# A change to a kernel

A Trainium2 kernel in raw Bass. Each change is traced through the code before it is run; then its result is given, and at the end why.

## The inputs

From the reference program:

~~~python
D_MODEL = 1024
BATCH = 1
SEQ = 256
DEPTH = 2
GRID_W = 64
CTX_LEN = 256
N_MIXERS = 2
POOL_WINDOWS = (2, 4, 8, 16)
POOL_GROUP = D_MODEL // len(POOL_WINDOWS)
DN_HEADS = 8
DN_DK = D_MODEL // DN_HEADS
DN_DV = D_MODEL // DN_HEADS
DN_CONV = 5
DN_CHUNK = 64
DN_HK = DN_HEADS * DN_DK
DN_HV = DN_HEADS * DN_DV
DN_PROJ = 2 * DN_HK + 2 * DN_HV + 4 * DN_HEADS
N_GROUPS = 4
EXPERTS_PER_GROUP = 4
N_EXPERTS = N_GROUPS * EXPERTS_PER_GROUP
TOP_K = 2
D_EXPERT = D_MODEL // 4
DEEPNORM_ALPHA = (2.0 * DEPTH) ** 0.25
DEEPNORM_BETA = (8.0 * DEPTH) ** -0.25
LN_EPS = 1e-5
N_POOL_LAYERS = (DEPTH + 1) // 2
N_DN_LAYERS = DEPTH // 2
kernel_name = "hybrid_pool_deltanet_moe_prefix_dit"
~~~

The reference program's inputs, by name, type and shape:

~~~text
x: float32 [1, 256, 1024]
c: float32 [1, 1024]
ctx: float32 [1, 256, 1024]
c_ctx: float32 [1024]
w_mod: float32 [2, 1024, 6144]
b_mod: float32 [2, 6144]
ln_g: float32 [2, 2, 1024]
ln_b: float32 [2, 2, 1024]
pool_w: float32 [1, 4, 256, 256]
pool_scale: float32 [1, 1024]
dn_w_in: float32 [1, 1024, 4128]
dn_conv: float32 [1, 5, 3072]
dn_a_log: float32 [1, 2, 8]
dn_dt_bias: float32 [1, 2, 8]
dn_norm: float32 [1, 128]
dn_w_out: float32 [1, 1024, 1024]
w_router: float32 [1024, 16]
b_router: float32 [16]
w_gate: float32 [2, 16, 1024, 256]
w_up: float32 [2, 16, 1024, 256]
w_down: float32 [2, 16, 256, 1024]
~~~

## The kernel

This version passes the check below. Parts that the changes do not touch are left out, as marked.

~~~python
import math
from contextlib import ExitStack
import concourse.bass as bass
from concourse import mybir
F32 = mybir.dt.float32
I32 = mybir.dt.int32
U32 = mybir.dt.uint32
ALU = mybir.AluOpType
ACT = mybir.ActivationFunctionType
AXX = mybir.AxisListType.X
P = 128
D = 1024
KD = D // P
SEQ = 256
CTX = 256
GRID_W = 64
DEPTH = 2
HALF = P // 2
MT = SEQ // HALF
XT = SEQ // P
N_GROUPS = 4
PER_GROUP = 4
N_EXPERTS = N_GROUPS * PER_GROUP
FE = D // 4
FC = FE // P
TILE = 64
TILES = 36
PAD = 8 * MT * P
EXPERT_SLOTS = 4
MAX_TILES = MT * P // TILE
WINDOWS = (2, 4, 8, 16)
NW = len(WINDOWS)
PG = D // NW
HEADS = 8
TAPS = 5
ALPHA = (2.0 * DEPTH) ** 0.25
LN_EPS = 1e-5
L2_EPS = 1e-6
BANK = 512
NCH = 6 * D // BANK
QUAD = 4
NQ = NCH // QUAD
SLOTS = 6
COL = P // QUAD
SHIFT1, SCALE1, GATE1, SHIFT2, SCALE2, GATE2 = range(6)
CONV_ROWS = TAPS * 3 * D // P
C_IDENT, C_ONES, C_UPPER, C_UPPER_IN, C_LOWER_IN, C_IOTA = 0, 3, 4, 5, 6, 7
C_NEG_F, C_NEG_B = 11, 12
C_LEVEL_F, C_LEVEL_B = 13, 20
C_SEL_MIX, C_SEL_LAT = 1, 2
C_SLOT = 27
N_CONST = 28
EARLY = 3 * P
LEVELS = 7
def declare(nc, ctx):
    class Names:
        pass
    m = Names()
    def sb(name, shape, dt=F32):
        return ctx.enter_context(nc.sbuf_tensor(name, shape, dt))
    m.const = sb("const", [P, N_CONST * P])
    m.x = sb("x_rows", [P, MT, D])
    m.h = sb("h_rows", [P, MT, D])
    m.hT = sb("h_cols", [P, KD, MT * P])
    m.mod = sb("modulation", [P, 6 * D])
    m.sums = sb("mod_sums", [P, 2, BANK])
    m.c_cols = sb("c_cols", [P, KD, COL])
    m.ln = sb("ln_vectors", [P, 2, D])
    m.ring = sb("weight_ring", [P, 6, 2048])
    m.arena = sb("arena", [P, 14336])
    m.c_rows = sb("c_rows", [2 * KD, P])
    m.c_silu = sb("c_silu", [2 * KD, P])
    m.small = sb("small", [P, 768])
    m.meta = sb("tile_counts", [P, 2 * N_EXPERTS + 1], I32)
    m.token_of = sb("token_of_slot", [TILE, TILES], U32)
    m.place_of = sb("place_of_slot", [P, TILES], U32)
    m.row_now = sb("row_now", [TILE, 2], U32)
    m.place_now = sb("place_now", [P, 2], U32)
    m.ps = ctx.enter_context(nc.psum_tensor("banks", [P, 8, BANK], F32))
    return m
def columns(m):
    class Names:
        pass
    v = Names()
    c = m.const
    v.ident = c[:, C_IDENT * P:(C_IDENT + 1) * P]
    v.spread = [c[:, i * P:(i + 1) * P] for i in (C_SEL_MIX, C_SEL_LAT)]
    v.ones = c[:, C_ONES * P:(C_ONES + 1) * P]
    v.upper = c[:, C_UPPER * P:(C_UPPER + 1) * P]
    v.upper_in = c[:, C_UPPER_IN * P:(C_UPPER_IN + 1) * P]
    v.lower_in = c[:, C_LOWER_IN * P:(C_LOWER_IN + 1) * P]
    a = m.arena
    v.pool_m = a[:, 0:8192].rearrange("p (w t n) -> p w t n", w=NW, t=MT)
    v.pool_w = a[:, 8192:10240].rearrange("p (w c n) -> p w c n", w=NW, c=PG // P)
    v.tmp = a[:, 10240:12288].rearrange("p (b n) -> p b n", b=2)
    v.pool_scale = a[:, 12288:13312]
    w = 3 * 2048
    v.rows_in = [a[0:TILE, w + u * D:w + (u + 1) * D] for u in range(2)]
    v.rows_flat = a[0:TILE, w + 2048:w + 3072]
    v.rows = v.rows_flat.rearrange("p (n k) -> p k n", k=KD)
    v.slots_T = a[:, w + 3072:w + 3584].rearrange("p (k n) -> p k n", k=KD)
    w += 3584 + 928
    v.silu = a[:, w:w + P]
    v.hid_rows = a[:, w + P:w + 2 * P]
    v.hidden = a[:, w + 2 * P:w + 3 * P].rearrange("p (f n) -> p f n", f=FC)
    v.y_tile = [a[:, w + 384 + u * BANK:w + 384 + (u + 1) * BANK] for u in range(2)]
    v.back = a[:, 0:8192].rearrange("p (t c n) -> p t c n", t=MT, c=2)
    r = 12288
    v.logits_T = a[0:N_EXPERTS, r:r + 512]
    v.lo_hot = a[:, r + 512:r + 1024].rearrange("p (j n) -> p j n", n=TILE)
    v.hi_hot = a[:, 10240:10240 + 288].rearrange("p (j n) -> p j n", n=TILES)
    v.dest = a[:, 10240 + 288:10240 + 352]
    v.masked = a[:, 10240 + 352:10240 + 416]
    r += 128
    v.over = a[0:N_EXPERTS, r + 1408:r + 1416]
    v.expert_tiles = a[0:N_EXPERTS, r + 1416:r + 1417]
    v.tiles_wide = a[0:N_EXPERTS, r + 1424:r + 1552]
    v.place = a[:, r + 1552:r + 1560]
    v.place_bits = a[:, r + 1664:r + 1664 + 24 + TILES + 4].bitcast(U32)
    v.place_parts = a[:, r + 1584:r + 1600]
    v.beaten = a[:, r + 1608:r + 1800]
    v.row_id = c[:, C_SLOT * P + TILE:C_SLOT * P + TILE + 2 * MT].rearrange("p (c t) -> p c t", c=2)
    v.half_id = c[:, C_SLOT * P + TILE + 2 * MT:C_SLOT * P + TILE + 2 * MT + 1]
    s = m.small
    v.w_router = s[:, 0:128].rearrange("p (k e) -> p k e", k=KD)
    v.b_router = s[:, 128:144]
    v.scores = s[:, 144:208]
    v.sel = s[:, 208:272]
    v.pairs = s[:, 272:368]
    v.combine = s[:, 368:432]
    v.hot = s[:, 432:496]
# ... lines 132 to 143 left out
class Layer:
    def __init__(self, n, tiles, x_tiles):
        self.n, self.tiles, self.x_tiles = n, tiles, x_tiles
        self.tag = f"moe{n}_"
        self.h_base = n * MT
        self.turn_base = 2 * n * MT
def build(nc, in_x, in_c, in_ctx, in_c_ctx, in_w_mod, in_b_mod,
# ... lines 151 to 154 left out
    with ExitStack() as ctx:
# ... lines 156 to 158 left out
        def s(name):
            if name not in sems:
                sems[name] = ctx.enter_context(nc.semaphore(name))
            return sems[name]
        L0 = Layer(0, MT, tuple(range(MT)))
        L1 = Layer(1, XT, (0, 2))
        LN_BASE = {"ln0a_": 0, "ln0b_": MT, "ln1a_": 2 * MT, "ln1b_": 2 * MT + XT}
        H_BASE = {"ln0a_": 0, "ln1a_": MT}
        block = ctx.enter_context(nc.Block())
        def mod_vec(which):
            return m.mod[:, which * D:(which + 1) * D]
        def mod_slot(n):
            return n % SLOTS if n < 5 * KD else 4 + n % 2
        def mod_loaded(n):
            slot = mod_slot(n)
            return f"mod_w{slot}", 16 * sum(1 for i in range(n + 1) if mod_slot(i) == slot)
        def mod_before(n):
            return max((i for i in range(n) if mod_slot(i) == mod_slot(n)), default=None)
        def sp_mod_bias(sp, q):
            layer, part = divmod(q, NQ)
            if q < 2:
                sp.wait_ge(s("sums_clear"), 1)
            else:
                sp.wait_ge(s("mod_spread"), QUAD * (q - 1))
            row = in_b_mod[layer].rearrange("(q j n) -> q j n", q=NQ, j=QUAD)
            for j in range(QUAD):
                sp.dma_start(m.sums[j * COL:j * COL + 2, q % 2, :], row[part, j].partition_broadcast(2)
                             ).then_inc(s(f"mod_b{q % 2}"), 16)
        def sp_mod(sp, q, k0=0, k1=KD):
            layer, part = divmod(q, NQ)
            src = in_w_mod[layer].rearrange("(k p) n -> k p n", p=P)
            for k in range(k0, k1):
                n = KD * q + k
                if mod_before(n) is not None:
                    sp.wait_ge(s("mod_mm"), mod_before(n) + 1)
                sp.dma_start(m.ring[:, mod_slot(n), :], src[k][:, part * QUAD * BANK:(part + 1) * QUAD * BANK]
                             ).then_inc(s(mod_loaded(n)[0]), 16)
                if k == 0:
                    sp_mod_bias(sp, q)
        def pe_mod(pe, q, k):
            n = KD * q + k
            if k == 0 and q > 0:
                pe.wait_ge(s("mod_summed"), q)
            pe.wait_ge(s(mod_loaded(n)[0]), mod_loaded(n)[1])
            w = m.ring[:, mod_slot(n), :].rearrange("p (j n) -> p j n", j=QUAD)
            for j in range(QUAD):
                mm = pe.matmul(m.ps[j * COL:(j + 1) * COL, 0, :], m.c_cols[:, k, :], w[:, j, :],
                               start=(k == 0), stop=(k == KD - 1))
            mm.then_inc(s("mod_mm"), 1)
        def pe_mod_spread(pe, q, which):
            pe.wait_ge(s("mod_summed"), q + 1)
            for j in range(QUAD):
                n = QUAD * q + j
                if n >= 2:
                    pe.wait_ge(s("mod_ready"), n - 1)
                rows = slice(j * COL, j * COL + 2)
                pe.matmul(m.ps[:, 1 + j % 2, :], v.spread[which][rows, :], m.sums[rows, q % 2, :], start=True, stop=True
                          ).then_inc(s("mod_spread"), 1)
        def dve_mod(dve, q):
            dve.wait_ge(s("mod_mm"), KD * (q + 1))
            dve.wait_ge(s(f"mod_b{q % 2}"), 16 * QUAD * (q // 2 + 1))
            dve.tensor_tensor(m.sums[:, q % 2, :], m.ps[:, 0, :], m.sums[:, q % 2, :], ALU.add).then_inc(s("mod_summed"), 1)
        def act_mod(act, q):
            for j in range(QUAD):
                n = QUAD * (q % NQ) + j
                act.wait_ge(s("mod_spread"), QUAD * q + j + 1)
                act.copy(m.mod[:, n * BANK:(n + 1) * BANK], m.ps[:, 1 + j % 2, :]).then_inc(s("mod_ready"), 1)
# ... lines 226 to 255 left out
        def dve_modulate(dve, tag, n, xt, ht, which):
            c = LN_BASE[tag] + n
            dve.wait_ge(s("ln_x"), c + 1)
            h = m.h[:, ht, :]
            hc = H_BASE[tag] + n
            dve.scalar_tensor_tensor(out=h, in0=mod_vec(which[1]), scalar=1.0, in1=m.x[:, xt, :],
                                     op0=ALU.add, op1=ALU.mult).then_inc(s("ln_h_scaled"), 1)
            dve.wait_ge(s("ln_h_scaled"), hc + 1)
            dve.tensor_tensor(h, h, mod_vec(which[0]), ALU.add).then_inc(s("ln_h"), 1)
        def act_norm(act, tag, n, xt):
            b = n % 2
            c = LN_BASE[tag] + n
            act.wait_ge(s("ln_var"), c + 1)
            act.activation(v.std[:, b:b + 1], v.mean_var[:, b, 1:2], ACT.Sqrt, bias=v.eps).then_inc(s("ln_std"), 1)
            act.wait_ge(s("ln_centre"), c + 1)
            act.activation(v.tmp[:, b, :], m.x[:, xt, :], ACT.Identity, bias=v.shift_ln[:, b:b + 1],
                           scale=v.rstd[:, b:b + 1]).then_inc(s("ln_normed"), 1)
# ... lines 273 to 285 left out
        def sp_expert(sp, L, e, slot):
            n = L.n * N_EXPERTS + e
            for a, w in ((0, w_gate_flat), (1, w_up_flat)):
                sp.dma_start(gate_up_flat[slot][:, a, :], w[bass.ds(n * D, D), :].rearrange("(p k) f -> p (k f)", p=P)
                             ).then_inc(s(f"expert_w{slot}"), 16)
            sp.dma_start(expert_down[slot], w_down_flat[bass.ds(n * FE, FE), :].rearrange("(c p) n -> p c n", p=P)
                         ).then_inc(s(f"expert_w{slot}"), 16)
        def expert_count(eng, e):
            nt = eng.value_load(m.meta[0:1, bass.ds(e, 1)], min_val=1, max_val=MAX_TILES)
            tb = eng.value_load(m.meta[0:1, bass.ds(e + N_EXPERTS, 1)], min_val=0, max_val=32)
            return nt, tb
        def tile_total(eng):
            return eng.value_load(m.meta[0:1, 2 * N_EXPERTS:2 * N_EXPERTS + 1], min_val=N_EXPERTS, max_val=32)
        def sp_moe_first(sp, L):
            for slot in range(2):
                sp_expert(sp, L, slot, slot)
        def sp_moe(sp, L):
            sp.wait_ge(s("h_stored"), 16 * (L.h_base + L.tiles))
            sp.wait_ge(s("router_mm"), 5 * L.n + 1)
            sp_expert(sp, L, 3, 3)
            sp.wait_ge(s("router_meta"), L.n + 1)
            with sp.Fori(0, N_EXPERTS // EXPERT_SLOTS - 1) as g:
                for slot in range(EXPERT_SLOTS):
                    e = EXPERT_SLOTS * g + slot
                    nt, tb = expert_count(sp, e)
                    sp.wait_ge(s(L.tag + "down"), tb + nt)
                    sp_expert(sp, L, e + EXPERT_SLOTS, slot)
        def pe_router(pe, L, beside=lambda: None):
            t_ = L.tag
            for n in range(2 * L.tiles):
                t, half = divmod(n, 2)
                if half == 0:
                    pe.wait_ge(s("ln_h"), L.h_base + t + 1)
                if n >= 2:
                    pe.wait_ge(s("router_hT"), L.turn_base + n - 1)
# ... lines 321 to 323 left out
                mm.then_inc(s("router_turned"), 1)
            pe.wait_ge(s("router_hT"), L.turn_base + 2 * L.tiles)
            pe.wait_ge(s("small_loads"), 32)
            for k in range(KD):
                mm = pe.matmul(m.ps[0:N_EXPERTS, 4, 0:L.tiles * P], v.w_router[:, k, :],
                               m.hT[:, k, 0:L.tiles * P], start=(k == 0), stop=(k == KD - 1))
            mm.then_inc(s("router_mm"), 1)
            pe.wait_ge(s("router_logits_T"), L.n + 1)
            for t in range(L.tiles):
                mm = pe.transpose(m.ps[:, 5, t * N_EXPERTS:(t + 1) * N_EXPERTS], v.logits_T[:, t * P:(t + 1) * P],
                                  v.ident[0:N_EXPERTS, 0:N_EXPERTS])
            mm.then_inc(s("router_mm"), 1)
            beside()
            T, E = L.tiles, N_EXPERTS
# ... lines 338 to 352 left out
            for j in range(2 * T):
                for h in range(2):
                    mm = pe.matmul(m.ps[h * TILE:(h + 1) * TILE, 5, 0:TILES], v.lo_hot[:, j, :], v.hi_hot[:, j, :],
                                   start=(j == 0), stop=(j == 2 * T - 1))
            mm.then_inc(s("router_mm"), 1)
        def act_router(act, L):
            t_ = L.tag
            for n in range(2 * L.tiles):
                t, half = divmod(n, 2)
                act.wait_ge(s("router_turned"), L.turn_base + n + 1)
                act.copy(m.hT[:, 4 * half:4 * half + 4, t * P:(t + 1) * P],
                         m.ps[:, 6 + n % 2, :].rearrange("p (k n) -> p k n", k=4)).then_inc(s("router_hT"), 1)
            act.wait_ge(s("router_mm"), 5 * L.n + 1)
            act.copy(v.logits_T[:, 0:L.tiles * P], m.ps[0:N_EXPERTS, 4, 0:L.tiles * P]).then_inc(s("router_logits_T"), 1)
            act.wait_ge(s("router_mm"), 5 * L.n + 2)
            act.activation(v.scores[:, 0:L.tiles * N_EXPERTS], m.ps[:, 5, 0:L.tiles * N_EXPERTS],
                           ACT.Sigmoid).then_inc(s("router_scores"), 1)
        route_steps = [0]
        def dve_router(dve, L):
            t_ = L.tag
            T, E, G, Q = L.tiles, N_EXPERTS, N_GROUPS, PER_GROUP
            def did(ins):
                route_steps[0] += 1
                ins.then_inc(s("route_step"), 1)
                return route_steps[0]
            def need(n):
                dve.wait_ge(s("route_step"), n)
# ... lines 380 to 385 left out
            need(did(dve.tensor_tensor(sel.rearrange("p (t e) -> p t e", t=T), scores.rearrange("p (t e) -> p t e", t=T),
                                       v.b_router.unsqueeze(1).to_broadcast([P, T, E]), ALU.add)))
            pairs = v.pairs[:, 0:T * G * 6].rearrange("p (a q) -> p a q", q=6)
            at = 0
            for d in range(1, Q):
                n = did(dve.tensor_tensor(pairs[:, :, at:at + Q - d], by_group[:, :, 0:Q - d], by_group[:, :, d:Q], ALU.add))
                at += Q - d
            gsum = v.group_sum[:, 0:T * G]
            gsum3 = gsum.rearrange("p (t g) -> p t g", t=T)
# ... lines 395 to 399 left out
            def compare(d):
                did(dve.tensor_tensor(beaten[:, :, d:Q, d - 1], by_group[:, :, 0:Q - d], by_group[:, :, d:Q], ALU.is_ge))
                return did(dve.tensor_tensor(beaten[:, :, 0:Q - d, 3 - d], by_group[:, :, 0:Q - d], by_group[:, :, d:Q], ALU.is_lt))
            need(n)
            n = did(dve.tensor_reduce(gsum, pairs, AXX, ALU.max))
            compare(1)
            need(n)
# ... lines 407 to 427 left out
            dve.wait_ge(s("router_mm"), 5 * L.n + 3)
            need(did(dve.tensor_scalar(v.over, v.const_iota[0:E, TILE - 1:8 * TILE:TILE], m.ps[0:E, 5, T * E:T * E + 1], None,
                                       ALU.is_lt)))
            need(did(dve.tensor_reduce(v.expert_tiles, v.over, AXX, ALU.add)))
# ... lines 432 to 439 left out
            need(did(dve.tensor_copy(m.meta[:, :], m.ps[:, 4, T * E:T * E + 2 * E + 1])))
            need(did(dve.tensor_scalar(odd, total, 1, None, ALU.bitwise_and)))
            did(dve.tensor_tensor(total, total, odd, ALU.add))
            need(did(dve.tensor_tensor(m.meta[:, E - 1:E], m.meta[:, E - 1:E], odd, ALU.add)))
            dve.sem_inc(s("router_meta"), 1)
            dest = v.dest[:, 0:T * E]
            dest3 = dest.rearrange("p (t e) -> p t e", t=T)
            need(did(dve.tensor_scalar(dest, m.ps[:, 4, 0:T * E], 1.0, None, ALU.add)))
            need(did(dve.scalar_tensor_tensor(
                out=dest3, in0=m.ps[:, 4, T * E + E:T * E + 2 * E].unsqueeze(1).to_broadcast([P, T, E]), scalar=float(TILE),
                in1=dest3, op0=ALU.mult, op1=ALU.add)))
            need(did(dve.tensor_tensor(dest, dest, hot, ALU.mult)))
            place = v.place[:, 0:2 * T]
            did(dve.tensor_reduce(place[:, T:2 * T], dest3, AXX, ALU.max))
            need(did(dve.tensor_reduce(place[:, 0:T], dest3, AXX, ALU.add)))
            need(did(dve.tensor_tensor(place[:, 0:T], place[:, 0:T], place[:, T:2 * T], ALU.subtract)))
            slot_of = v.place_bits[:, 16:16 + 2 * T]
            need(did(dve.tensor_scalar(slot_of, place, -1.0, None, ALU.add)))
            hi, lo = v.place_bits[:, 0:2 * T], v.place_bits[:, 8:8 + 2 * T]
            did(dve.tensor_scalar(hi, slot_of, 6, None, ALU.logical_shift_right))
            need(did(dve.tensor_scalar(lo, slot_of, TILE - 1, None, ALU.bitwise_and)))
            hi_f, lo_f = v.place_parts[:, 0:2 * T], v.place_parts[:, 8:8 + 2 * T]
            did(dve.tensor_copy(hi_f, hi))
            need(did(dve.tensor_copy(lo_f, lo)))
            lo_hot, hi_hot = v.lo_hot[:, 0:2 * T, :], v.hi_hot[:, 0:2 * T, :]
            n = did(dve.scalar_tensor_tensor(
                out=hi_hot, in0=v.const_iota[:, 0:TILES].unsqueeze(1).to_broadcast([P, 2 * T, TILES]), scalar=-1.0,
                in1=hi_f.unsqueeze(2).to_broadcast([P, 2 * T, TILES]), op0=ALU.add, op1=ALU.is_equal))
            did(dve.scalar_tensor_tensor(
                out=lo_hot, in0=v.const_iota[:, 0:TILE].unsqueeze(1).to_broadcast([P, 2 * T, TILE]), scalar=-1.0,
                in1=lo_f.unsqueeze(2).to_broadcast([P, 2 * T, TILE]), op0=ALU.add, op1=ALU.is_equal))
            need(n)
            for c in range(2):
                ids = hi_hot[:, c * T:(c + 1) * T, :]
                n = did(dve.tensor_tensor(ids, ids, v.row_id[:, c, 0:T].unsqueeze(2).to_broadcast([P, T, TILES]), ALU.mult))
            need(n)
            dve.sem_inc(s("router_places"), 1)
            for c in range(2):
                masked = v.masked[:, 0:T * E].rearrange("p (t e) -> p t e", t=T)
                need(did(dve.tensor_tensor(masked, dest3, place[:, c * T:(c + 1) * T].unsqueeze(2).to_broadcast([P, T, E]),
                                           ALU.is_equal)))
                need(did(dve.tensor_tensor(masked, masked, comb3, ALU.mult)))
                ins = dve.tensor_reduce(v.weights[:, c, 0:T], masked, AXX, ALU.add)
                if c == 0:
                    need(did(ins))
                    dve.wait_ge(s("router_mm"), 5 * L.n + 5)
                    table = v.place_bits[0:TILE, 24:24 + TILES]
                    need(did(dve.tensor_scalar(table, m.ps[0:TILE, 5, 0:TILES], float(PAD), None, ALU.add)))
                    dve.tensor_scalar(m.row_now[:, :], table[:, 0:2], MT * P - 1, None, ALU.bitwise_and
                                      ).then_inc(s("router_table"), 1)
                    dve.tensor_scalar(m.token_of[:, :], table, MT * P - 1, None, ALU.bitwise_and).then_inc(s("router_table"), 1)
                    dve.tensor_scalar(m.place_of[:, :], m.ps[:, 5, 0:TILES], 2.0, v.half_id, ALU.mult, ALU.add
                                      ).then_inc(s("router_table"), 1)
                else:
                    ins.then_inc(s("router_weights"), 1)
        h_dram = nc.dram_tensor("h_of_tokens", (MT * P, D), F32).ap()
        y_dram = nc.dram_tensor("y_of_tokens", (2 * MT * P, D), F32).ap()
        y_halves = y_dram.rearrange("r (h n) -> (r h) n", h=2)
        B_GU, B_HID, B_TURN, B_DOWN = 0, 2, 6, 7
        def pe_moe(pe, L):
            t_ = L.tag
            def turn(k0, k1):
                for k in range(k0, k1):
                    mm = pe.transpose(m.ps[:, B_TURN, k * TILE:(k + 1) * TILE], v.rows[:, k, :], v.ident[0:TILE, 0:TILE])
                return mm
            def column_half(bank, h):
                return m.ps[h * TILE:(h + 1) * TILE, bank, :]
            pe.wait_ge(s(t_ + "rows_copied"), 1)
            turn(0, KD).then_inc(s("turned_first"), 1)
            pe.wait_ge(s("router_meta"), L.n + 1)
            nt, tb = expert_count(pe, 0)
            for e in range(N_EXPERTS):
                slot = e % EXPERT_SLOTS
                w_gu, w_d = expert_gate_up[slot], expert_down[slot]
                with pe.Fori(0, nt) as i:
                    q = tb + i
                    pe.wait_ge(s(f"expert_w{slot}"), 48 * (e // EXPERT_SLOTS) + 48 * (EXPERT_SLOTS * L.n + 1))
                    pe.wait_ge(s(t_ + "slots_T"), q + 1)
                    pe.wait_ge(s(t_ + "rows_copied"), q + 2)
                    for k in range(KD):
                        for h in range(2):
                            mm = pe.matmul(column_half(B_GU, h)[:, 0:2 * P], v.slots_T[:, k, :], w_gu[:, :, k, h * P:(h + 1) * P],
                                           start=(k == 0), stop=(k == KD - 1))
                    mm.then_inc(s(t_ + "gate_up"), 1)
                    if e + 1 < N_EXPERTS:
                        after = expert_count(pe, e + 1)
                    turn(0, KD // 2)
                    pe.wait_ge(s(t_ + "hid_rows"), q + 1)
                    pe.transpose(m.ps[:, B_HID, 0:P], v.hid_rows, v.ident).then_inc(s(t_ + "hid_turned"), 1)
# ... lines 529 to 536 left out
        def act_moe(act, L):
            t_ = L.tag
            act.activation(m.c_silu[:, :], m.c_rows[:, :], ACT.Silu)
            def copied(u):
                act.copy(v.rows_flat, v.rows_in[u]).then_inc(s(t_ + "rows_copied"), 1)
            def tile(j, u, first=False):
                q = 2 * j + u
                act.wait_ge(s(t_ + "gate_up"), q + 1)
                act.activation(v.silu, m.ps[:, B_GU, 0:P], ACT.Silu).then_inc(s(t_ + "silu"), 1)
                act.wait_ge(s(t_ + "turned"), q + 1)
                act.wait_ge(s(t_ + f"rows{u}"), 16 * j + 32)
                copied(u)
                act.wait_ge(s(t_ + "down"), q + 1)
                if not first:
                    act.wait_ge(s(t_ + f"y_stored{u}"), 16 * j)
                act.copy(v.y_tile[u], m.ps[:, B_DOWN, :]).then_inc(s(t_ + f"y_tile{u}"), 1)
            act.wait_ge(s(t_ + "rows0"), 16)
            copied(0)
            act.wait_ge(s("turned_first"), L.n + 1)
            act.wait_ge(s(t_ + "rows1"), 16)
            copied(1)
            act.wait_ge(s("router_meta"), L.n + 1)
            pairs = tile_total(act) // 2
            tile(0, 0, True)
            tile(0, 1, True)
            with act.Fori(1, pairs) as j:
                tile(j, 0)
                tile(j, 1)
        def dve_moe(dve, L):
            t_ = L.tag
            def turned():
                dve.tensor_copy(v.slots_T, m.ps[:, B_TURN, :].rearrange("p (k n) -> p k n", k=KD)).then_inc(s(t_ + "slots_T"), 1)
            dve.wait_ge(s("turned_first"), L.n + 1)
            turned()
            with dve.Fori(0, tile_total(dve)) as q:
                dve.wait_ge(s(t_ + "silu"), q + 1)
                dve.tensor_tensor(v.hid_rows, v.silu, m.ps[:, B_GU, P:2 * P], ALU.mult).then_inc(s(t_ + "hid_rows"), 1)
                dve.wait_ge(s(t_ + "hid_turned"), q + 1)
                dve.tensor_copy(v.hidden.rearrange("p f n -> p (f n)"), m.ps[:, B_HID, 0:P]).then_inc(s(t_ + "hidden"), 1)
                dve.wait_ge(s(t_ + "turned"), q + 1)
                turned()
        def pool_moe(pool, L):
            t_ = L.tag
            for t in range(L.tiles):
                pool.wait_ge(s("ln_h"), L.h_base + t + 1)
                pool.dma_start(h_dram[t * P:(t + 1) * P, :], m.h[:, t, :]).then_inc(s("h_stored"), 16)
            pool.wait_ge(s("router_table"), 3 * L.n + 3)
            def rows(u):
                pool.indirect_dma_start(v.rows_in[u], None, h_dram, bass.IndirectOffsetOnAxis(m.row_now[:, u:u + 1], 0)
                                        ).then_inc(s(t_ + f"rows{u}"), 16)
            pool.wait_ge(s("h_stored"), 16 * (L.h_base + L.tiles))
            rows(0)
            rows(1)
            pool.wait_ge(s("router_meta"), L.n + 1)
            pairs = tile_total(pool) // 2
            last_row = pool.to_reg(4 * MT * P - 1)
            def pair(j, first=False):
                for u in range(2):
                    pool.wait_ge(s(t_ + "rows_copied"), 2 * j + u - 1)
                    pool.tensor_copy(m.row_now[:, u:u + 1], m.token_of[:, bass.ds(2 * j + u, 1)]).then_inc(s(t_ + f"row_now{u}"), 1)
                    pool.wait_ge(s("h_stored"), 16 * (L.h_base + L.tiles))
                    pool.wait_ge(s(t_ + f"row_now{u}"), j)
                    rows(u)
                    if not first:
                        pool.wait_ge(s(t_ + f"y_stored{u}"), 16 * j - 16)
                    pool.tensor_copy(m.place_now[:, u:u + 1], m.place_of[:, bass.ds(2 * j + u - 2, 1)]
                                     ).then_inc(s(t_ + f"place_now{u}"), 1)
                    pool.wait_ge(s("router_table"), 3 * L.n + 3)
                    pool.wait_ge(s(t_ + f"place_now{u}"), j)
                    pool.wait_ge(s(t_ + f"y_tile{u}"), j)
                    pool.indirect_dma_start(y_halves, bass.IndirectOffsetOnAxis(m.place_now[:, u:u + 1], 0), v.y_tile[u], None,
                                            bounds_check=last_row, oob_is_err=False).then_inc(s(t_ + f"y_stored{u}"), 16)
            pair(1, True)
            with pool.Fori(2, pairs + 1) as j:
                pair(j)
        def sp_back(sp, L):
            pairs = tile_total(sp) // 2
            for u in range(2):
                sp.wait_ge(s(L.tag + f"y_stored{u}"), 16 * pairs)
            for t in range(L.tiles):
                if t >= 2:
                    sp.wait_ge(s("y_weighted"), L.h_base + t - 1)
                for c in range(2):
                    row = (c * MT + t) * P
                    sp.dma_start(v.back[:, t, c, :], y_dram[row:row + P, :]).then_inc(s(f"y_back{t % 2}"), 16)
        def act_back(act, L, t):
            act.wait_ge(s("router_weights"), L.n + 1)
            act.wait_ge(s(f"y_back{t % 2}"), 32 * (2 * L.n + t // 2 + 1))
            act.activation(v.back[:, t, 0, :], v.back[:, t, 0, :], ACT.Identity, scale=v.weights[:, 0, t:t + 1]
                           ).then_inc(s("y_weighted"), 1)
        def act_moe_norms(act, L, tag):
            act_back(act, L, 0)
            for t in range(L.tiles):
                if t + 1 < L.tiles:
                    act_back(act, L, t + 1)
                act_norm(act, tag, t, L.x_tiles[t])
        def dve_back(dve, L, t):
            n = L.h_base + t + 1
            y = v.back[:, t, 0, :]
            dve.wait_ge(s("y_weighted"), n)
            dve.scalar_tensor_tensor(out=y, in0=v.back[:, t, 1, :], scalar=v.weights[:, 1, t:t + 1], in1=y, op0=ALU.mult,
                                     op1=ALU.add).then_inc(s("y_mixed"), 1)
            dve.wait_ge(s("y_mixed"), n)
        def pe_pool(pe, beside, between, after):
            for c in range(KD):
                if c == 0:
                    pe.wait_ge(s("in0_h"), MT)
                    pe.wait_ge(s("pool_m"), 16)
                if c >= 2:
                    pe.wait_ge(s("pooled_T"), c - 1)
                for t in range(MT):
                    mm = pe.matmul(m.ps[:, 3 + c % 2, :], m.h[:, t, c * P:(c + 1) * P], v.pool_m[:, c * P // PG, t, :],
                                   start=(t == 0), stop=(t == MT - 1))
                mm.then_inc(s("pooled"), 1)
                beside(c)
            between()
            pe.wait_ge(s("pooled_T"), KD)
            pe.wait_ge(s("pool_vectors"), 32)
            for t in range(MT):
                if t >= 2:
# ... lines 657 to 664 left out
        def act_pool(act):
            for c in range(KD):
                act.wait_ge(s("pooled"), c + 1)
                act.copy(m.hT[:, c, :], m.ps[:, 3 + c % 2, :]).then_inc(s("pooled_T"), 1)
        def pool_y(t):
            return m.ps[:, 3 + 2 * (t % 2):5 + 2 * (t % 2), :].rearrange("p a n -> p (a n)")
        TT = (CTX + SEQ) // P
        CT = CTX // P
        ORDER = ((0, 1, 2, 3), (1, 0, 3, 2))
        a = m.arena
        at = [0]
        def take(n, shape=None, **kw):
            r = a[:, at[0]:at[0] + n]
            at[0] += n
            return r.rearrange(shape, **kw) if shape else r
        norm_g = take(128)
        taps = take(128)
        w_ab = take(256, "p (k n) -> p k n", k=KD)
        NV = 2 * HEADS
# ... lines 684 to 697 left out
        NBT = [take(512, "p (t n) -> p t n", t=TT) for _ in range(2)]
        QK = [take(256, "p (t n) -> p t n", t=XT) for _ in range(2)]
# ... lines 700 to 708 left out
        o_ss, o_rs = take(2), take(2)
        assert at[0] <= 13312, at[0]
        X = [take(512, "p (t n) -> p t n", t=TT) for _ in range(2)]
        assert at[0] <= 14336, at[0]
        conv_rows = k_rows.rearrange("p t n -> p (t n)")[0:CONV_ROWS, 0:P]
        abT = exp_q.rearrange("p d n -> p (d n)")[0:2 * NV, :]
# ... lines 715 to 717 left out
        gc_dram = nc.dram_tensor("decay_rows", (TT * NV, P), F32).ap()
# ... lines 719 to 721 left out
        def vec(x, t, d, h):
            return x[:, bass.ds(t * NV + d * HEADS + h, 1)]
        def vecs(x, d, h):
            return x.rearrange("p (t c) -> p t c", t=TT)[:, :, bass.ds(d * HEADS + h, 1)].to_broadcast([P, TT, P])
        def marks(keys):
            return {k: n + 1 for n, k in enumerate(keys)}
        DIRS = (0, 1)
        LAST = LEVELS - 1
        RP = marks([(k, st, d) for st in range(TT) for k in ("kS", "v", "S") for d in DIRS
                    if not (k == "kS" and st == 0) and not (k == "S" and st == TT - 1)])
        RD = marks([(k, st, d) for st in range(TT) for ks in (("r",), ("vd", "vn"), ("S",)) for d in DIRS for k in ks
                    if not (k == "r" and st == 0) and not (k in ("vd", "S") and st == TT - 1)
                    and not (k == "vn" and st < CT)])
        def bank(n):
            return m.ps[:, n, :]
        def bank4(n):
            return m.ps[:, n, :].rearrange("p (t n) -> p t n", t=TT)
        def P_bank(d):
            return 3 * d
        def act_dn_small(act):
            act.dma_start(conv_rows, in_dn_conv[0].rearrange("j (c n) -> (j c) n", n=P)).then_inc(s("dn_small"), 16)
            act.dma_start(w_ab, in_dn_w_in[0].rearrange("(k p) n -> p k n", p=P)[:, :, 4 * D:4 * D + 2 * NV]
                         ).then_inc(s("dn_small"), 16)
            act.dma_start(dt_b, in_dn_dt_bias[0].rearrange("d h -> (d h)").partition_broadcast(P)).then_inc(s("dn_small"), 16)
            act.dma_start(a_neg, in_dn_a_log[0].rearrange("d h -> (d h)").partition_broadcast(P)).then_inc(s("dn_small"), 16)
            act.dma_start(norm_g, in_dn_norm[0].partition_broadcast(P)).then_inc(s("dn_small"), 16)
        def sp_head(sp, h, b):
            w = in_dn_w_in[0].rearrange("(k p) n -> p k n", p=P)
            for j, c in enumerate((1, 2, 0, 3)):
                sp.dma_start(head_w[b][:, j, :, :], w[:, :, bass.ds(c * D + h * P, P)]).then_inc(s(f"head_w{b}"), 16)
        SIDE = {"k_rows": (6, 0), "k+": (6, 1), "out-": (6, 2), "q+": (6, 3), "k_norm+": (6, 4),
                "q_norm+": (6, 5), "kk+": (6, 6), "v_rows": (7, 0), "v+": (7, 1), "z+": (7, 2), "qk+": (7, 3)}
        SIDE6, SIDE7 = 7, 4
        AHEAD6, AHEAD7 = 5, 3
        AHEAD = {"k+": 0, "v+": 0, "q+": 1, "z+": 1, "k_norm+": 2, "q_norm+": 3, "kk+": 4, "qk+": 2}
        SETUP = -1
        def side(key, h, use=None):
            b, n = SIDE[key]
            if isinstance(h, int) and h == SETUP:
                return b, AHEAD[key]
            per, ahead = (SIDE6, AHEAD6) if b == 6 else (SIDE7, AHEAD7)
            return b, per * h + ahead + (n if use is None else use)
        def side_free(pe, key, h, use=None):
            b, n = side(key, h, use)
            if not (isinstance(n, int) and n == 0):
                pe.wait_ge(s(f"side{b}_read"), n)
        def side_made(mm, key, h):
            mm.then_inc(s(f"side{side(key, h)[0]}_mm"), 1)
        def side_wait(eng, key, h, use=None):
            b, n = side(key, h, use)
            eng.wait_ge(s(f"side{b}_mm"), n + 1)
        def side_done(ins, key, h):
            ins.then_inc(s(f"side{side(key, h)[0]}_read"), 1)
        PROJ = ("k+", "v+", "q+", "z+")
# ... lines 776 to 806 left out
        def conv_out(j, b):
            return (kT[b], vT, qT[b])[j]
        def dve_conv(dve, h, b, j):
# ... lines 810 to 817 left out
            for c in range(TAPS):
                tap = taps[:, bass.ds(h + (c * 3 * HEADS + chunk), 1)]
                src = pad[j][:, :, c:c + SEQ]
                if c == 0:
# ... lines 822 to 826 left out
        def act_conv(act, h, b, j):
            act.wait_ge(s("conv_step"), 3 * TAPS * (h + 1) + TAPS * (j + 1))
            act.activation(conv_out(j, b), conv_out(j, b), ACT.Silu).then_inc(s("conv_silu"), 1)
        def pool_square(pool, h, b, j, first=False):
            pool.wait_ge(s("conv_silu"), 3 * (h + 1) + (1, 0, 3)[j])
            if not (isinstance(h, int) and h == SETUP):
                side_wait(pool, ("k_norm+", None, "q_norm+")[j], SETUP if first else h - 1)
            src, dst = ((kT[b], k_square), None, (qT[b], q_square))[j]
            pool.tensor_tensor(dst, src, src, ALU.mult).then_inc(s("squares"), 1)
        def pe_norm(pe, h, j):
            key = ("k_norm+", None, "q_norm+")[j]
            side_free(pe, key, h)
            pe.wait_ge(s("squares"), 2 * (h + 1) + 1 + j // 2)
            src, n = ((k_square, 512), None, (q_square, 256))[j]
            side_made(pe.matmul(bank(6)[:, 0:n], v.ones, src, start=True, stop=True), key, h)
        def act_norm_root(act, h, j):
            key = ("k_norm+", None, "q_norm+")[j]
            side_wait(act, key, h)
            if j == 2:
                act.wait_ge(s("k_normed"), h + 2)
            elif not (isinstance(h, int) and h == SETUP):
                act.wait_ge(s("q_normed"), h + 1)
            n = 512 if j == 0 else 256
            side_done(act.activation(norm[:, 0:n], bank(6)[:, 0:n], ACT.Sqrt, bias=v.l2_eps), key, h)
# ... lines 851 to 863 left out
        def sp_along(sp, h):
            if not (isinstance(h, int) and h == SETUP):
                sp.wait_ge(s("decay_exp"), 2 * (h + 1))
                sp.wait_ge(s("exp_q"), h + 1)
            rows = gc_dram.rearrange("(t d h) n -> h d t n", t=TT, d=2)[bass.ds(h + 1, 1)]
            for d in DIRS:
                sp.dma_start(along[:, d], rows[0, d].partition_broadcast(P)).then_inc(s("along"), 16)
        def dve_decay(dve, h):
            dve.wait_ge(s("along"), 32 * (h + 1) + 32)
            for d in DIRS:
                neg = m.const[:, (C_NEG_F + d) * P:(C_NEG_F + d + 1) * P].unsqueeze(1).to_broadcast([P, TT, P])
                dve.tensor_tensor(decay[d], along[:, d], neg, ALU.add).then_inc(s("decay_step"), 1)
            for d in DIRS:
                dve.wait_ge(s("decay_step"), 2 * (h + 1) + d + 1)
                dve.tensor_tensor(decay[d], decay[d], vecs(gc, d, h + 1), ALU.subtract).then_inc(s("decay_exp"), 1)
        def act_decay(act, h):
            act.wait_ge(s("along"), 32 * (h + 1) + 32)
            if not (isinstance(h, int) and h == SETUP):
                act.wait_ge(s("q_dec"), 2 * (h + 1))
            act.activation(exp_q.rearrange("p d (t n) -> p d t n", t=XT), along[:, :, CT:TT, :], ACT.Exp
                           ).then_inc(s("exp_q"), 1)
            for d in DIRS:
                act.wait_ge(s("decay_exp"), 2 * (h + 1) + d + 1)
                act.activation(decay[d], decay[d], ACT.Exp).then_inc(s("decay"), 1)
# ... lines 888 to 902 left out
        def dve_nbt(dve, h, d):
            side_wait(dve, "kk+", h)
            dve.wait_ge(s("decay"), 2 * (h + 1) + d + 1)
            ins = dve.tensor_tensor(NBT[d], decay[d], bank4(6), ALU.mult)
            if d == 0:
                ins.then_inc(s("nbt_step"), 1)
                dve.wait_ge(s("nbt_step"), h + 2)
            else:
                side_done(ins, "kk+", h)
                bk, n_side = side("kk+", h)
                dve.wait_ge(s(f"side{bk}_read"), n_side + 1)
            dve.tensor_tensor(NBT[d], NBT[d], vecs(beta, d, h + 1), ALU.mult).then_inc(s("nbt"), 1)
        def dve_queries(dve, h, b, first):
            side_wait(dve, "qk+", SETUP if first else h - 1)
            if not first:
                dve.wait_ge(s("o_done"), h)
            for d in DIRS:
                ins = dve.tensor_tensor(QK[d], decay[d][:, CT:TT, :],
                                        bank(7)[:, 0:SEQ].rearrange("p (t n) -> p t n", t=XT), ALU.mult)
            side_done(ins, "qk+", h)
            dve.wait_ge(s("exp_q"), h + 1)
            dve.wait_ge(s("q_normed"), h + 1)
            for d in DIRS:
                dve.tensor_tensor(qT_dec[d], qT[b], exp_q[:, d, :], ALU.mult).then_inc(s("q_dec"), 1)
        def pe_rows(pe, h, b, j):
            key = ("k_rows", "v_rows")[j]
            side_free(pe, key, h)
            if j == 1:
                pe.wait_ge(s("conv_silu"), 3 * h + 2)
            for t in range(TT):
                mm = pe.transpose(bank(6 + j)[:, t * P:(t + 1) * P], (kT[b], vT)[j][:, t * P:(t + 1) * P], v.ident)
            side_made(mm, key, h)
        def act_rows(act, h, j):
            key = ("k_rows", "v_rows")[j]
            side_wait(act, key, h)
            side_done(act.copy((k_rows, v_rows)[j], bank4(6 + j)), key, h)
        def pool_gate(pool, h, first):
            bk, n = side("z+", SETUP if first else h - 1)
            pool.wait_ge(s(f"side{bk}_read"), n + 1)
            if not first:
                pool.wait_ge(s("o_gated"), h)
            pool.tensor_tensor(z_gate, z_silu, norm_g.unsqueeze(1).to_broadcast([P, XT, P]), ALU.mult
                               ).then_inc(s("z_gate"), 1)
        def pe_inverse(pe, h, fill):
            def turn(n, d):
                pe.wait_ge(s("inv_x"), 2 * LEVELS * h + 2 * n + d + 1)
                for t in range(TT):
                    mm = pe.transpose(bank(P_bank(d) + 2)[:, t * P:(t + 1) * P], X[d][:, t, :], v.ident)
                mm.then_inc(s("inv_turned"), 1)
# ... lines 952 to 976 left out
        def act_inverse(act, h, fill):
            for n in range(LAST):
                for d in DIRS:
                    act.wait_ge(s("inv_turned"), 2 * LAST * h + 2 * n + d + 1)
                    act.copy(XTr[d], bank4(P_bank(d) + 2)).then_inc(s("inv_xt"), 1)
                fill(n)
# ... lines 983 to 1063 left out
        def act_output_rows(act, h):
            act.wait_ge(s("o_done"), h + 1)
            act.copy(o_rows, m.ps[:, 4:6, 0:P]).then_inc(s("o_rows"), 1)
        def act_output_std(act, h):
            act.wait_ge(s("o_squares"), h + 1)
            act.activation(o_ss, o_ss, ACT.Sqrt, bias=v.l2_eps, scale=1.0 / P).then_inc(s("o_std"), 1)
        def dve_output_squares(dve, h):
            dve.wait_ge(s("o_rows"), h + 1)
            dve.tensor_tensor(square, o_rows, o_rows, ALU.mult).then_inc(s("o_step"), 1)
            dve.wait_ge(s("o_step"), 3 * h + 1)
            dve.tensor_reduce(o_ss, square, AXX, ALU.add).then_inc(s("o_squares"), 1)
        def dve_output(dve, h):
            dve.wait_ge(s("o_std"), h + 1)
            dve.reciprocal(o_rs, o_ss).then_inc(s("o_step"), 1)
            dve.wait_ge(s("o_step"), 3 * h + 2)
            dve.tensor_tensor(o_rows, o_rows, o_rs.unsqueeze(2).to_broadcast([P, XT, P]), ALU.mult
                              ).then_inc(s("o_step"), 1)
            dve.wait_ge(s("o_step"), 3 * h + 3)
            dve.wait_ge(s("z_gate"), h + 1)
            dve.tensor_tensor(o_rows, o_rows, z_gate, ALU.mult).then_inc(s("o_gated"), 1)
        def pe_output(pe, h, use=None):
            side_free(pe, "out-", h, use)
            pe.wait_ge(s("o_gated"), h)
            for t in range(XT):
                mm = pe.transpose(bank(6)[:, t * P:(t + 1) * P], o_rows[:, t, :], v.ident)
            side_made(mm, "out-", h)
        def act_output(act, h, use=None):
            side_wait(act, "out-", h, use)
            side_done(act.copy(oT[:, bass.ds(h - 1, 1), :].rearrange("p a n -> p (a n)"), bank(6)[:, 0:SEQ]),
                      "out-", h)
        def pe_head(pe, h, b, first=False, last=False):
            def beside(n):
# ... lines 1096 to 1107 left out
                if n == 2:
                    if first:
                        pe.sem_inc(s("side6_mm"), 1)
                    else:
                        pe_output(pe, h)
# ... lines 1113 to 1120 left out
        def act_head(act, h, b, first=False, last=False):
            act_rows(act, h, 0)
            def beside(n):
# ... lines 1124 to 1133 left out
                if n == 1:
                    act_conv(act, h, 1 - b, 0)
                    if first:
                        act.wait_ge(s("side6_mm"), side("out-", h)[1] + 1)
                        act.sem_inc(s("side6_read"), 1)
                    else:
                        act_output(act, h)
# ... lines 1141 to 1177 left out
        def pool_head(pool, h, b, first=False, last=False):
            pool_gate(pool, h, first)
            if not last:
                pool_square(pool, h, 1 - b, 0, first)
                pool_square(pool, h, 1 - b, 2, first)
        def heads(eng, one):
            one(eng, 0, 0, first=True)
            with eng.Fori(0, (HEADS - 2) // 2) as i:
                one(eng, 2 * i + 1, 1)
                one(eng, 2 * i + 2, 0)
            one(eng, HEADS - 1, 1, last=True)
# ... lines 1189 to 1210 left out
        def pe_dn_cumulate(pe):
            pe.wait_ge(s("dn_gates"), 2)
            W = TT * NV
            pe.matmul(bank(3)[:, 0:W], v.upper_in, gate_a, start=True, stop=True)
            pe.matmul(bank(3)[:, W:2 * W], v.lower_in, gate_a, start=True, stop=True)
            pe.matmul(bank(3)[:, 2 * W:3 * W], v.ones, gate_a, start=True, stop=True).then_inc(s("dn_setup_mm"), 1)
            pe.wait_ge(s("dn_gates"), 3)
            pe.wait_ge(s("dn_setup_rows"), 1)
            pe.transpose(bank(5)[0:W, 0:P], gc, v.ident).then_inc(s("dn_setup_mm"), 1)
        def pe_dn_first(pe, beside):
            for j in range(4):
                pe_project(pe, SETUP, 0, j)
                beside(j)
            for j in (0, 2):
                pe_norm(pe, SETUP, j)
            for j in range(2):
                pe_products(pe, SETUP, 0, j)
# ... lines 1228 to 1249 left out
        def act_dn_exps(act):
            act.wait_ge(s("dn_setup_mm"), 5)
            act.copy(gcT, bank(5)[0:TT * NV, 0:P]).then_inc(s("dn_setup_rows"), 1)
            act.activation(neg_eg, gc, ACT.Exp).then_inc(s("exps"), 1)
            act.activation(g_last, total, ACT.Exp).then_inc(s("exps"), 1)
            act.activation(bdec, bdec, ACT.Exp).then_inc(s("exps"), 1)
        def act_dn_first(act):
            act_project(act, SETUP, 0)
            for j in range(3):
                act_project(act, SETUP, j + 1)
                act_conv(act, SETUP, 0, j)
            for j in (0, 2):
                act_norm_root(act, SETUP, j)
            act_decay(act, SETUP)
        def dve_dn_setup(dve):
# ... lines 1265 to 1267 left out
            def then(ins):
                n[0] += 1
                ins.then_inc(s("dn_step"), 1)
                dve.wait_ge(s("dn_step"), n[0])
# ... lines 1272 to 1282 left out
            W = TT * NV
# ... lines 1284 to 1302 left out
        def pe_dn_out(pe):
            pe.wait_ge(s("w_out"), 32)
            pe.wait_ge(s("side6_read"), SIDE6 * (HEADS - 1) + AHEAD6 + 3)
            for t in range(XT):
                for half in range(2):
                    for h in range(HEADS):
                        mm = pe.matmul(bank(2 * t + half), oT[:, h, t * P:(t + 1) * P],
                                       w_out[h // 4][:, h % 4, half * BANK:(half + 1) * BANK],
                                       start=(h == 0), stop=(h == HEADS - 1))
                mm.then_inc(s("dn_y"), 1)
        def dn_y(t):
            return m.ps[:, 2 * t:2 * t + 2, :].rearrange("p a n -> p (a n)")
        def ln_loads(act, layer, sub):
            act.dma_start(m.ln[:, 0, :], in_ln_g[layer, sub].partition_broadcast(P)).then_inc(s("ln_vec"), 16)
            act.dma_start(m.ln[:, 1, :], in_ln_b[layer, sub].partition_broadcast(P)).then_inc(s("ln_vec"), 16)
# ... lines 1318 to 1367 left out
        def _(pool):
            pool_moe(pool, L0)
            pool.wait_ge(s("dn_gates"), 3)
            pool.wait_ge(s("x_moved"), 32)
            pool_square(pool, SETUP, 0, 0)
            pool_square(pool, SETUP, 0, 2)
            heads(pool, pool_head)
            pool_moe(pool, L1)
# ... lines 1376 to 1454 left out
            def first_h(tag, biased):
                dve.wait_ge(s("mod_ready"), biased)
                for t in range(MT):
                    h = m.h[:, t, :]
                    dve.scalar_tensor_tensor(out=h, in0=mod_vec(SCALE1), scalar=1.0, in1=m.x[:, t, :],
                                             op0=ALU.add, op1=ALU.mult).then_inc(s(tag + "scaled"), 1)
                    dve.wait_ge(s(tag + "scaled"), t + 1)
                    dve.tensor_tensor(h, h, mod_vec(SHIFT1), ALU.add).then_inc(s(tag + "h"), 1)
# ... lines 1463 to 1504 left out
def constants():
    import numpy as np
    i, j = np.arange(P)[:, None], np.arange(P)[None, :]
    c = np.zeros((P, N_CONST * P), np.float32)
    def put(at, value):
        c[:, at * P:at * P + value.shape[1]] = value
    put(C_IDENT, i == j)
    put(C_SEL_MIX, i % COL == np.where(j < HALF, 0, 1))
# ... lines 1513 to 1516 left out
    put(C_LOWER_IN, i >= j)
    ids = C_SLOT * P + TILE
    c[:, ids:ids + 2 * MT] = i + P * np.arange(2 * MT)[None, :] - PAD
    c[:, ids + 2 * MT] = 2 * PAD + (np.arange(P) >= TILE)
    put(C_IOTA, np.tile(np.arange(1, MT * P + 1), (P, 1)))
    put(C_NEG_F, np.where(i <= j, 0.0, -1e30))
# ... lines 1523 to 1528 left out
    def box(n, k):
        b = np.zeros((n, n))
        for t in range(n):
            lo, hi = max(t - k // 2, 0), min(t + k - k // 2, n)
            b[t, lo:hi] = 1.0 / (hi - lo)
        return b
# ... lines 1535 to 1547 left out
_INS = ["x", "c", "ctx", "c_ctx", "w_mod", "b_mod", "ln_g", "ln_b", "pool_w", "pool_scale", "dn_w_in", "dn_conv",
        "dn_a_log", "dn_dt_bias", "dn_norm", "dn_w_out", "w_router", "b_router", "w_gate", "w_up", "w_down"]
def kernel(**inputs):
# ... lines 1551 to 1557 left out
    for name, a in given:
        a = _np.ascontiguousarray(a)
        arrays[f"in_{name}_dram"] = a
        args.append(nc.dram_tensor(f"in_{name}_dram", a.shape, F32, kind="ExternalInput").ap())
    args.append(nc.dram_tensor("out_dram", (1, SEQ, D), F32, kind="ExternalOutput").ap())
# ... lines 1563 to 1565 left out
~~~

## The check

Each version is built for the chip and then run in the instruction-level simulator with its race detector on. The run must end, and the outputs must be finite and agree with the reference within bounds. A version can fail by a data race, a semaphore race, a deadlock, NaN or inf, wrong values, a read of memory that it has not written, or a refusal by the build. The simulator fills memory that was never written with NaN and refuses most reads of bytes that still belong to an earlier tile.

## Change 1, to the kernel above

~~~diff
--- before.py
+++ after.py
@@ -74,7 +74,7 @@
     m.meta = sb("tile_counts", [P, 2 * N_EXPERTS + 1], I32)
     m.token_of = sb("token_of_slot", [TILE, TILES], U32)
     m.place_of = sb("place_of_slot", [P, TILES], U32)
-    m.row_now = sb("row_now", [TILE, 2], U32)
+    m.row_now = sb("row_now", [TILE, 4], U32)
     m.place_now = sb("place_now", [P, 2], U32)
     m.ps = ctx.enter_context(nc.psum_tensor("banks", [P, 8, BANK], F32))
     return m
@@ -485,7 +485,7 @@
                     dve.wait_ge(s("router_mm"), 5 * L.n + 5)
                     table = v.place_bits[0:TILE, 24:24 + TILES]
                     need(did(dve.tensor_scalar(table, m.ps[0:TILE, 5, 0:TILES], float(PAD), None, ALU.add)))
-                    dve.tensor_scalar(m.row_now[:, :], table[:, 0:2], MT * P - 1, None, ALU.bitwise_and
+                    dve.tensor_scalar(m.row_now[:, :], table[:, 0:4], MT * P - 1, None, ALU.bitwise_and
                                       ).then_inc(s("router_table"), 1)
                     dve.tensor_scalar(m.token_of[:, :], table, MT * P - 1, None, ALU.bitwise_and).then_inc(s("router_table"), 1)
                     dve.tensor_scalar(m.place_of[:, :], m.ps[:, 5, 0:TILES], 2.0, v.half_id, ALU.mult, ALU.add
@@ -581,22 +581,20 @@
                 pool.wait_ge(s("ln_h"), L.h_base + t + 1)
                 pool.dma_start(h_dram[t * P:(t + 1) * P, :], m.h[:, t, :]).then_inc(s("h_stored"), 16)
             pool.wait_ge(s("router_table"), 3 * L.n + 3)
-            def rows(u):
-                pool.indirect_dma_start(v.rows_in[u], None, h_dram, bass.IndirectOffsetOnAxis(m.row_now[:, u:u + 1], 0)
+            def rows(u, at):
+                pool.indirect_dma_start(v.rows_in[u], None, h_dram, bass.IndirectOffsetOnAxis(m.row_now[:, at:at + 1], 0)
                                         ).then_inc(s(t_ + f"rows{u}"), 16)
             pool.wait_ge(s("h_stored"), 16 * (L.h_base + L.tiles))
-            rows(0)
-            rows(1)
+            for u in range(2):
+                rows(u, u)
+            for u in range(2):
+                pool.wait_ge(s(t_ + "rows_copied"), u + 1)
+                rows(u, 2 + u)
             pool.wait_ge(s("router_meta"), L.n + 1)
             pairs = tile_total(pool) // 2
             last_row = pool.to_reg(4 * MT * P - 1)
             def pair(j, first=False):
                 for u in range(2):
-                    pool.wait_ge(s(t_ + "rows_copied"), 2 * j + u - 1)
-                    pool.tensor_copy(m.row_now[:, u:u + 1], m.token_of[:, bass.ds(2 * j + u, 1)]).then_inc(s(t_ + f"row_now{u}"), 1)
-                    pool.wait_ge(s("h_stored"), 16 * (L.h_base + L.tiles))
-                    pool.wait_ge(s(t_ + f"row_now{u}"), j)
-                    rows(u)
                     if not first:
                         pool.wait_ge(s(t_ + f"y_stored{u}"), 16 * j - 16)
                     pool.tensor_copy(m.place_now[:, u:u + 1], m.place_of[:, bass.ds(2 * j + u - 2, 1)]
@@ -606,13 +604,23 @@
                     pool.wait_ge(s(t_ + f"y_tile{u}"), j)
                     pool.indirect_dma_start(y_halves, bass.IndirectOffsetOnAxis(m.place_now[:, u:u + 1], 0), v.y_tile[u], None,
                                             bounds_check=last_row, oob_is_err=False).then_inc(s(t_ + f"y_stored{u}"), 16)
+                    pool.wait_ge(s(t_ + "rows_copied"), 2 * j + u + 1)
+                    pool.tensor_copy(m.row_now[:, u:u + 1], m.token_of[:, bass.ds(2 * j + u + 2, 1)]
+                                     ).then_inc(s(t_ + f"row_now{u}"), 1)
+                    pool.wait_ge(s("h_stored"), 16 * (L.h_base + L.tiles))
+                    pool.wait_ge(s(t_ + f"row_now{u}"), j)
+                    rows(u, u)
             pair(1, True)
             with pool.Fori(2, pairs + 1) as j:
                 pair(j)
+            for u in range(2):
+                pool.wait_ge(s(t_ + f"rows{u}"), 16 * pairs + 32)
+            pool.sem_inc(s("rows_drained"), 1)
         def sp_back(sp, L):
             pairs = tile_total(sp) // 2
             for u in range(2):
                 sp.wait_ge(s(L.tag + f"y_stored{u}"), 16 * pairs)
+            sp.wait_ge(s("rows_drained"), L.n + 1)
             for t in range(L.tiles):
                 if t >= 2:
                     sp.wait_ge(s("y_weighted"), L.h_base + t - 1)
~~~

### Trace

1. The diff, hunk by hunk.
 - `declare`: `row_now` grows from `[TILE, 2]` to `[TILE, 4]` U32.
 - `dve_router`: the write to `m.row_now` takes `table[:, 0:4]`.
 - `pool_moe` prologue: `rows(u, at)` selects an index column. Tiles 0 and 1 load as before. New loads `rows(u, 2 + u)` follow a wait on `rows_copied` of u+1.
 - `pair`: the block with the `rows_copied` wait, the `row_now` copy, the `h_stored` and `row_now{u}` waits and `rows(u)` moves behind the y store. Its token column is now `2 * j + u + 2` and its wait `2 * j + u + 1`.
 - After the loop: waits on `rows{u}` of `16 * pairs + 32`, then an increment of the new semaphore `rows_drained`.
 - `sp_back`: an added wait on `rows_drained`.

2. Space in bytes per partition. const 14336, x 16384, h 16384, hT 16384, modulation 24576, sums 4096, c_cols 1024, ln 8192, ring 49152, arena 57344, c_rows 512, c_silu 512, small 3072: total 211968. meta 132, token_of 144, place_of 144, row_now 16, place_now 8 bring it to 212412. The Trainium skill's SBUF page gives about 208 KiB usable, 212992. Rounding each of the last five up to 32 bytes gives 212512. It fits.

3. Who writes columns 2 and 3 of `row_now`? `table` is `v.place_bits[0:TILE, 24:24 + TILES]`, 36 columns, all written by the `need`-guarded `tensor_scalar` from `m.ps[0:TILE, 5, 0:TILES]`. The `[64, 4]` output matches `table[:, 0:4]` and is SBUF to SBUF with the same dtype as before. The write increments `router_table`. Pool waits for `3 * L.n + 3`, meaning all three writes of the layer, before any `rows` call. An empty slot yields PAD = 4096, and 4096 & 511 = 0, a valid row.

4. ACT's numbering. The prologue copies tile 0 (`rows_copied` 1) and tile 1 (2). In `tile(j, u)` with q = 2j+u, ACT waits `rows{u}` >= 16j+32 and copies, reaching q+3, so it copies tile q+2. In the new prologue, `rows(0, 2)` loads tile 2 into `rows_in[0]` after count 1, when tile 0 has been read. `rows(1, 3)` loads tile 3 after count 2. These bring `rows0` and `rows1` to 32, exactly what `tile(0, u)` awaits.

5. Buffer reuse in `pair`. At j=1, u=0 Pool waits for 3 (tile 2 copied) and loads tile 4. At u=1 it waits for 4 and loads tile 5. At j=5, u=0 it waits for 11: tile 10 has been copied, and tile 12 goes to `rows_in[0]`. At j=pairs=16, u=1 it waits for 34. ACT's last tile has q=31 and makes the count 34. The wait is reachable and each load follows the read of its slot.

6. Does the column index overrun? `tile_total` is bounded by 32, so pairs <= 16. The last index is 2*16+1+2 = 35, and `token_of` has 36 columns, so it is the last legal one. The loop `Fori(2, pairs + 1)` ends at j=pairs, as the `y_stored` count 16*pairs in `sp_back` requires. Real totals: layer 0 has 512 tokens times 2 = 1024 places, so at most 16+15 = 31 tiles, made even as 32. The bound holds, with no margin left.

7. Could the index column be rewritten under a gather? `row_now[:, u]` is overwritten at j=1 after `rows_copied` >= 3+u. That count follows ACT's waits on `rows{u}` >= 16 and >= 32, so the gathers of tiles u and 2+u have landed. In later trips the count 2j+u+1 implies the gather of tile 2j+u completed, which is the previous user of the column. The copy's own completion is awaited by `row_now{u}` >= j, and it increments once per trip, so the value is exact. Columns 2 and 3 are next written by the router of layer 1.

8. Two gathers on one semaphore in flight? The Trainium skill's DMA page warns that increments of two in-flight DMAs on one semaphore can mix. Here the second gather of each u waits on a copy that itself waited for the full count of the first. Trip j waits on tile 2j+u's copy in the same way. At most one is in flight per `rows{u}`, so this closes.

9. Does the new order deadlock? Prologue: ACT's `copied(0)` needs only `rows0`. `copied(1)` needs `turned_first`, which PE gives after `rows_copied` >= 1. Neither depends on later Pool work. Trip 1, u=0: Pool waits `y_tile0` >= 1. ACT's `tile(0,0)` needs `rows0` >= 32, already issued, and its copy gives 3 before the y copy. Pool stores, then passes 3 and loads tile 4. u=1: `tile(0,1)` needs `rows1` >= 32, also issued in the prologue. ACT's `tile(1,0)` then needs `rows0` >= 48 (tile 4, just issued) and `y_stored0` >= 16 (also issued). General trip: `y_tile{u}` >= j needs tile 2j+u gathered, which trip j-1 issued. No cycle appears. PE waits `rows_copied` >= q+2, which ACT's tile q-1 supplies.

10. Waits removed from before the place copy. `rows_copied`, `h_stored` and `row_now{u}` no longer precede it. `place_now` reuse is guarded by `y_stored{u}` >= 16j-16, still directly in front. `place_of` is covered by the `router_table` wait at the top. The y store still has `place_now{u}` and `y_tile{u}` waits. The first trip of layer 1 overwrites `place_now` after layer 0's stores, which `sp_back` awaited and whose data the layer 1 input depends on.

11. The extra pair of gathers at the end. Issued per u: 2 + pairs, so the total is 16*pairs+32. ACT awaits only 16*(pairs-1)+32 = 16*pairs+16, so the last gather has no ACT reader. Who waits before its destination is reused? `v.back` covers `a[:, 0:8192]`, and `rows_in` is columns 6144 to 8191, where `back` for t=3 lands in layer 0. Pool's new waits reach exactly 16*pairs+32, and `rows_drained` then becomes L.n+1, which SP awaits before the first `back` load. The increment has one producer and follows the waits in Pool's stream. This closes the overlap.

12. Other memory the last gathers touch. They read `h_dram`, which layer 1's `pool.dma_start(h_dram...)` rewrites. Pool itself waited for the drain earlier in its stream. They read `row_now`, which DVE rewrites in layer 1's router. That follows `y_weighted`, `y_back` and hence `rows_drained`. Later DeltaNet tenants of columns 6144 to 8191 must already follow `back` of t=3. The SP program order and those loads are left out, but the overlap with `back` carries the order. In layer 1 `back` uses only columns 0 to 4095, and the drain still runs.

13. Semaphore legality: `sem_inc` is already used on DVE, PE and ACT. One name is added to a limited set; the full count cannot be formed from the printed lines. The indirect gather keeps one index column of 64 rows.

14. Weighing. No step found a fault. The riskiest new access is the unread final gather into `rows_in` beneath `v.back`, closed by `sp.wait_ge(s("rows_drained"), L.n + 1)`. Second is token column 35 of 36, within bounds. Residual doubt lies in the builder's range for the loop register and the hidden program order. The forecast is a pass.

Verdict before the run: it passes the check (chance of passing: 89 in 100).

### Result

The version passed the check. It also gave the right result on a Trainium2 chip.

## Why change 1 passed

A near version failed with a data race:

~~~text
RaceCondition: Single-core race (core 0)
WRITE(arena) without proper synchronization with prior op WRITE(arena) that updates moe0_rows1 to 224, but this WRITE only waited on moe0_rows1 >= 208. Both are SDMA packets (numbered per (queue, engine) ring, over the whole run, in the order their producers registered them): prior is packets on SWDGE queue 0 (qPoolDynamic) engines 0,1,2,3,4,5,6,7,8,9,10,11,12,13,14,15 (#55 on engine 0); current is packets on HWDGE queue of SP (qSPDynamicHW) engines 0,1,2,3,4,5,6,7,8,9,10,11,12,13,14,15 (#108 on engine 0): different DMA queues, and nothing but a waited semaphore orders packets across queues. R [cut]
[cut]
~~~

From that version to this one:

~~~diff
--- before.py
+++ after.py
@@ -614,8 +614,12 @@
             with pool.Fori(2, pairs + 1) as j:
                 pair(j)
+            for u in range(2):
+                pool.wait_ge(s(t_ + f"rows{u}"), 16 * pairs + 32)
+            pool.sem_inc(s("rows_drained"), 1)
         def sp_back(sp, L):
             pairs = tile_total(sp) // 2
             for u in range(2):
                 sp.wait_ge(s(L.tag + f"y_stored{u}"), 16 * pairs)
+            sp.wait_ge(s("rows_drained"), L.n + 1)
             for t in range(L.tiles):
                 if t >= 2:
~~~

Riskiest is the last gather of each buffer. Each `rows{u}` now gets two prologue gathers plus one per trip, so it ends at 16 * (pairs + 2) = `16 * pairs + 32`. ACT's last wait, `16 * j + 32` at j = pairs - 1, reaches only `16 * pairs + 16`, and for the last gather on `rows1` the y stores that SP awaits imply no more. The final gather has no reader, yet it writes `rows_in` (arena columns 6144 to 8191), the same columns as `v.back` for t = 3.

The near version's message fits: the prior write raises `moe0_rows1` to 224 while the current one waited only for 208. With pairs = 12 (inferred) these are 16 * 12 + 32 and 16 * 12 + 16. The prior is on Pool's SWDGE queue, the current on SP's; it is likely the t = 3 load in `sp_back`, which the cut message does not name.

The added Pool waits reach the full count, then `rows_drained` lets SP pass. The rule, from the message and the Trainium skill's DMA page, is that a waited full completion count orders DMAs across queues, and a lower count does not.

In the kernel before the change each `rows{u}` ended at `16 * pairs + 16`, so ACT awaited every gather and `y_stored{u}` carried that to SP.

The trace in hindsight. The forecast was right. Step 11 decided it: it counted 2 + pairs gathers against ACT's `16*pairs+16`, found the overlap with `v.back`, and named the `rows_drained` wait; the near version's 224 and 208 match those formulas. Step 12 partly rests on left-out lines for the order of the DeltaNet loads, and step 13 could not form the semaphore count. The build and the simulator pass settle both for this run, along with the loop register's range. The chip run gave the right result. Token column 35 of 36 in step 6 was not reached if pairs was 12 in layer 0, as inferred; the highest would be 2 * 12 + 1 + 2 = 27.

To carry over. When a prefetch is moved one step further ahead, compare the total DMA completions with the highest count any consumer awaits. If some gathers have no reader, check that whoever reuses their destination from another queue waits for the full count.
